# A change to a kernel

A Trainium2 kernel in raw Bass. Each change is traced through the code before it is run; then its result is given, and at the end why.

## The inputs

From the reference program:

~~~python
D_MODEL = 2048
BATCH = 1
SEQ = 512
DEPTH = 1
DEC_BATCH = 8
DEC_SEQ = 1
PAST_LEN = 4096
PAGE_SIZE = 128
GROUP_WIDTH = D_MODEL // 4
SSD_WIDTH = GROUP_WIDTH
SSD_HEAD_DIM = 64
SSD_HEADS = SSD_WIDTH // SSD_HEAD_DIM
SSD_GROUPS = 2
SSD_STATE = 64
SSD_CONV = 4
SSD_CHUNK = 128
XBC_WIDTH = SSD_WIDTH + 2 * SSD_GROUPS * SSD_STATE
S5_WIDTH = GROUP_WIDTH
S5_CH = 16
S5_GROUPS = S5_WIDTH // S5_CH
S5_STATE = 64
SC_WIDTH = GROUP_WIDTH
SC_CONV = 3
POOL_WIDTH = GROUP_WIDTH
POOL_WINDOWS = (2, 4, 8, 16)
POOL_GROUP = POOL_WIDTH // len(POOL_WINDOWS)
POOL_HIST = max(POOL_WINDOWS) - 1
N_MEM = 256
XA_HEADS = 4
XA_HEAD_DIM = D_MODEL // XA_HEADS
D_FF = 4 * D_MODEL
EPS = 1e-6
IN_SPLIT_SIZES = (SSD_WIDTH, XBC_WIDTH, SSD_HEADS, S5_WIDTH, SC_WIDTH, SC_WIDTH, SC_WIDTH, POOL_WIDTH)
IN_WIDTH = sum(IN_SPLIT_SIZES)
kernel_name = 'hymba_ssd_s5_conv_pool_step'
~~~

The reference program's inputs, by name, type and shape:

~~~text
x_prompt: float32 [1, 512, 2048]
x_sample: float32 [8, 1, 2048]
mem_prompt: float32 [1, 256, 2048]
state_ssd_conv: float32 [1, 8, 3, 768]
state_ssd: float32 [1, 8, 8, 64, 64]
state_s5_re: float32 [1, 8, 32, 64]
state_s5_im: float32 [1, 8, 32, 64]
state_sconv: float32 [1, 8, 2, 512]
state_pool: float32 [1, 8, 15, 512]
cache_mem_k: float32 [1, 8, 256, 4, 512]
cache_mem_v: float32 [1, 8, 256, 4, 512]
norm_mix_g: float32 [1, 2048]
w_in: float32 [1, 2048, 3848]
ssd_conv_w: float32 [1, 4, 768]
ssd_conv_b: float32 [1, 768]
ssd_dt_bias: float32 [1, 8]
ssd_a_log: float32 [1, 8]
ssd_d: float32 [1, 8]
s5_lam_re: float32 [1, 32, 64]
s5_lam_im: float32 [1, 32, 64]
s5_log_dt: float32 [1, 32]
s5_b_re: float32 [1, 32, 64, 16]
s5_b_im: float32 [1, 32, 64, 16]
s5_c_re: float32 [1, 32, 16, 64]
s5_c_im: float32 [1, 32, 16, 64]
s5_d: float32 [1, 512]
s5_w_glu: float32 [1, 512, 512]
s5_b_glu: float32 [1, 512]
sc_conv_w: float32 [1, 3, 512]
pool_w: float32 [1, 4, 128, 128]
pool_scale: float32 [1, 512]
mix_out_g: float32 [1, 2048]
w_out: float32 [1, 2048, 2048]
norm_xa_g: float32 [1, 2048]
norm_mem_g: float32 [1, 2048]
w_q: float32 [1, 2048, 2048]
w_k: float32 [1, 2048, 2048]
w_v: float32 [1, 2048, 2048]
w_o: float32 [1, 2048, 2048]
norm_mlp_g: float32 [1, 2048]
w_up: float32 [1, 2048, 8192]
w_down: float32 [1, 8192, 2048]
final_norm_g: float32 [2048]
~~~

## The kernel

This version passes the check below. Parts that the changes do not touch are left out, as marked.

~~~python
from contextlib import ExitStack
import numpy as np
import concourse.bass as bass
from concourse import mybir
from concourse.alu_op_type import AluOpType as ALU
F32 = mybir.dt.float32
F32R = mybir.dt.float32r
ACT = mybir.ActivationFunctionType
AX = mybir.AxisListType
P = 128
D = 2048
KT = D // P
SEQ = 512
# ... lines 14 to 19 stand in the diff
DFF = 4 * D
EPS = 1e-6
NH = 8
HD = 64
CH = 128
NC = SEQ // CH
NST = 16
# ... lines 27 to 43 left out
NCH = SEQ // LC
# ... lines 45 to 49 left out
FIRST = (0, 2, 1, 3)
# ... lines 51 to 75 left out
    def __call__(self, ins, sem=None):
        sem = sem or self.own
        ins.then_inc(sem, 1)
        self.n[sem] = self.n.get(sem, 0) + 1
        at = self.n[sem]
# ... lines 81 to 91 left out
def build(nc, io, consts_ap, outs):
# ... lines 93 to 95 left out
    xscr = nc.dram_tensor("xscr", [P, KT, TOK], F32, kind="Internal").ap()
# ... lines 97 to 102 left out
    R_H = base
    R_A = R_H + KT * TOK * 4
    R_B = R_A + 2 * KT * TOK * 4
    R_W = R_B + 2 * KT * TOK * 4
    R_S = R_W + 10 * 4096
    here = {"at": R_S}
    def at(name, shape, off, dt=F32):
        return nc.alloc_sbuf_tensor_at(name, shape, dt, offset=off)
    def small(name, shape, dt=F32):
        n = 4
        for s in shape[1:]:
            n *= s
        t = at(name, shape, here["at"], dt)
        here["at"] += (n + 31) // 32 * 32
        assert here["at"] <= 229344, here["at"]
        return t
    ctx = ExitStack()
    with ctx:
        def sem(name):
            return ctx.enter_context(nc.semaphore(name))
        h = at("h", [P, KT, TOK], R_H)
        xT = at("xT", [P, KT, TOK], R_H)
        y = at("y", [P, KT, TOK], R_H)
        LO = KT * TOK * 4
        xh = at("xh", [P, KT, TOK], R_A, F32R)
        xl = at("xl", [P, KT, TOK], R_A + LO, F32R)
# ... lines 129 to 139 left out
        raw = at("raw", [P, 2, 1024], R_W)
        whi = at("whi", [P, 4, 1024], R_W + 8192, F32R)
        wlo = at("wlo", [P, 4, 1024], R_W + 8192 + 16384, F32R)
        xnat = at("xnat", [P, 5, D], R_B)
        mnat = at("mnat", [P, 2, D], R_B + 32768)
        msq = at("msq", [P, D], R_B + 24576)
# ... lines 146 to 151 stand in the diff
        plnat = at("plnat", [NS * PH, GW], R_H + 16640 + 5120)
        memh = at("memh", [P, KT, NMEM], R_B, F32R)
        meml = at("meml", [P, KT, NMEM], R_B + 16384, F32R)
        dte = at("dte", [NH, 3, TOK], R_H + 16640)
# ... lines 156 to 175 left out
        turn = at("turn", [P, 2, NST, NCH], R_H + 23808)
# ... lines 177 to 224 left out
        idn = small("idn", [P, P])
        ones = small("ones", [P, P])
        causal = small("causal", [P, P])
        mks = small("mks", [P, 112])
        gains = small("gains", [P, 6, KT])
# ... lines 230 to 233 left out
        dtb = small("dtb", [NH, 4])
        rB = small("rB", [P, TOK])
        po = at("po", [P, XAD], here["at"])
        ssq = small("ssq", [P, TOK])
# ... lines 238 to 247 stand in the diff
        plS = small("plS", [P, 4, NS])
        h0 = small("h0", [P, 2, NST, NS])
        sde = small("sde", [NH, 8])
        scn = small("scn", [P, 4, 10])
        cvt = small("cvt", [P, 6, 11])
        plt = small("plt", [P, 4, 23])
        s5o = small("s5o", [P, 2, NS + 1, NST])
        rmem = small("rmem", [P, 8])
# ... lines 256 to 261 stand in the diff
        prs = small("prs", [NS, NMEM])
        selq = small("selq", [48, NS], F32R)
        ssc = small("ssc", [P, 2, NS])
        rT = small("rT", [P, 8])
# ... lines 266 to 269 left out
        aux = ctx.enter_context(nc.psum_tensor("aux", [P, 4, 512], F32))
        s = Signals()
        s.cst_in = sem("cst_in")
        s.gain_in = sem("gain_in")
# ... lines 274 to 284 left out
        s.xs_st = sem("xs_st")
        s.raw0 = sem("raw0")
        s.raw1 = sem("raw1")
        s.w_hi = sem("w_hi")
        s.w_lo = sem("w_lo")
        s.pe_unit = sem("pe_unit")
        s.tile_free = sem("tile_free")
        s.x_tr = sem("x_tr")
        s.x_ev = sem("x_ev")
        s.split_hi = sem("split_hi")
        s.split_lo = sem("split_lo")
        s.sq_done = sem("sq_done")
        s.ss_done = sem("ss_done")
# ... lines 298 to 305 stand in the diff
        s.st_ev = sem("st_ev")
# ... lines 307 to 313 stand in the diff
        s.s5_ask = sem("s5_ask")
        s.s5_mm = sem("s5_mm")
# ... lines 316 to 345 left out
        s.cst2_in = sem("cst2_in")
# ... lines 347 to 426 left out
        s.pool_own = sem("pool_own")
        raw_rdy = (s.raw0, s.raw1)
        x_in = (s.x_in0, s.x_in1, s.x_in2, s.x_in3)
# ... lines 430 to 436 left out
        def halves(t):
            return t.rearrange("p (a b) -> p a b", a=2)
# ... lines 439 to 463 left out
        ctx.enter_context(nc.allow_non_contiguous_dma(reason="small parameters and states"))
        block = ctx.enter_context(nc.Block())
# ... lines 466 to 479 stand in the diff
                                            C_U5 + P * (slot // 2):C_U5 + P * (slot // 2) + P]).then_inc(raw_rdy[pos % 2], 16)
            def load(T, slot, src, shape):
                sp.wait_ge(s.w_hi, 4 * T + (slot - 1))
                sp.wait_ge(s.w_lo, 4 * T + (slot - 1))
                dst = raw[:, slot % 2, :].rearrange("p (k n) -> p k n", n=shape)
                sp.dma_start(dst, src).then_inc(raw_rdy[slot % 2], 16)
# ... lines 486 to 490 left out
            def dma(out, in_, sm):
                sp.dma_start(out, in_).then_inc(sm, 16)
# ... lines 493 to 502 stand in the diff
            dma(dwt[:], kp(io["w_in"])[:, :, C_DT:C_DT + NH], s.cst2_in)
            dma(dtb[:, 0:1], io["ssd_dt_bias"].rearrange("(h a) -> h a", a=1), s.cst2_in)
            dma(dtb[:, 1:2], io["ssd_a_log"].rearrange("(h a) -> h a", a=1), s.cst2_in)
# ... lines 506 to 509 left out
            sp.wait_ge(s.s5_y, 4)
            for i in range(2):
                sp.dma_start(mnat[:, i, :], io["mem"][P * i:P * i + P, :]).then_inc(s.mem_in, 16)
# ... lines 513 to 521 left out
            def load_piece(hd, i):
                n = 16 * hd + i
                kv, b = i // NS, i % NS
                if n >= 4:
                    j = n - 4
                    if (j % 16) < NS:
                        sp.wait_ge(s.ss_ev, NS * (j // 16) + j % 16 + 1)
                    else:
                        sp.wait_ge(s.spv, 2 * (j // 16) + (j % 16 - NS) // 4 + 1)
                else:
                    sp.wait_ge(s.split_lo, 32 + 16)
                src = io["cache_k" if kv == 0 else "cache_v"][b].rearrange("(m p) n -> p m n", p=P)
                sp.dma_start(piece[:, n % 4, :, :], src[:, :, XAD * hd:XAD * hd + XAD]).then_inc(pc_in[n % 4], 16)
# ... lines 535 to 573 left out
            for c in range(4):
                sp.wait_ge(s.f_nat, taken(5 * c + 5, True))
                sp.wait_ge(s.f_dve, taken(5 * c + 5, False))
# ... lines 577 to 579 left out
            sp.wait_ge(s.out_st, 16 * N_OUT)
        @block.gpsimd
        def _(pool):
            step = Steps(pool, s.pool_own)
            def lo_unit(T, slot):
                pool.wait_ge(s.w_hi, 4 * T + slot + 1)
                pool.tensor_tensor(wlo[:, slot, :], raw[:, slot % 2, :], whi[:, slot, :].bitcast(F32),
                                   ALU.subtract).then_inc(s.w_lo, 1)
            def lo_first(pos):
                pool.wait_ge(s.w_hi, pos + 1)
                pool.tensor_tensor(wlo[:, FIRST[pos], :], raw[:, pos % 2, :], whi[:, FIRST[pos], :].bitcast(F32),
                                   ALU.subtract).then_inc(s.w_lo, 1)
# ... lines 592 to 605 stand in the diff
                    pool.wait_ge(s.s5_dv, 1)
                else:
# ... lines 608 to 623 left out
            for k in range(12):
                pool.wait_ge(s.oh_hi, k + 1)
                pool.tensor_tensor(ol[:, k, :], q[:, k, :], oh[:, k, :].bitcast(F32), ALU.subtract).then_inc(s.oh_lo, 1)
# ... lines 627 to 629 left out
        def _(act):
            step = Steps(act, s.act_own)
            def hi_units(first, last, T0=T_KV):
                for g in range(first, last):
# ... lines 634 to 636 left out
                    act.activation(whi[:, slot, :], raw[:, slot % 2, :], ACT.Copy).then_inc(s.w_hi, 1)
            def hi_first(pos):
                act.wait_ge(raw_rdy[pos % 2], 16 * (pos // 2 + 1))
                act.activation(whi[:, FIRST[pos], :], raw[:, pos % 2, :], ACT.Copy).then_inc(s.w_hi, 1)
            def hi_turn(T):
                hi_slots(T, range(4))
            def hi_slots(T, slots):
                for slot in slots:
                    act.wait_ge(raw_rdy[slot % 2], 32 * T + 16 * (slot // 2 + 1))
                    act.wait_ge(s.pe_unit, 4 * T + (slot - 3))
                    act.activation(whi[:, slot, :], raw[:, slot % 2, :], ACT.Copy).then_inc(s.w_hi, 1)
# ... lines 648 to 657 stand in the diff
                rows(20 + 16 * i, 16, io[g].rearrange("(i h) n -> i (h n)", h=2))
            rows(52, 24, io["ssd_conv_w"].rearrange("j (k p) -> (j k) p", p=P))
            rows(76, 6, io["ssd_conv_b"].rearrange("(k p) -> k p", p=P))
# ... lines 661 to 672 stand in the diff
                act.wait_ge(s.row_tr, 2)
                t = lin[:, 2, 0:106]
                for out, src in ((s5p[:, 5, :], t[:, 0:16]), (c4[:, 0, :], t[:, 16:20]),
                                 (s5p[:, 3:5, :].rearrange("p a b -> p (a b)"), t[:, 20:52]),
                                 (cvw[:].rearrange("p k j -> p j k"), t[:, 52:76].rearrange("p (j k) -> p j k", j=4)),
                                 (cvb[:], t[:, 76:82]),
# ... lines 679 to 701 stand in the diff
            def turned(t):
                return t.rearrange("p (j k) -> p k j", j=LC)
            def lanes(t):
                return t.rearrange("(g c) n -> c g n", c=16)
            def turn_u(f):
# ... lines 707 to 709 left out
                step(act.activation(turned(up[:, f % 2, 0:SEQ]), chunked(u5[:, f, 0:SEQ]), ACT.Copy))
                step(act.activation(up[:, f % 2, SEQ:TOK], u5[:, f, SEQ:TOK], ACT.Copy))
# ... lines 712 to 727 stand in the diff
            dma(scnat[:], io["state_sconv"], s.st_in)
            dma(plnat[:], io["state_pool"], s.st_in)
            act.wait_ge(s.s5_ask, 1)
            act.activation(s5p[:, 5, :], s5p[:, 5, :], ACT.Exp).then_inc(s.s5_act, 1)
            act.wait_ge(s.s5_ask, 2)
# ... lines 733 to 748 stand in the diff
            def s5_weights(f):
                act.wait_ge(s.s5_mm, mm_n(f, 1))
                for c in range(2):
                    act.activation(etw[:, c, :, :].rearrange("p a b -> p (a b)"), aux[:, c, :], ACT.Copy).then_inc(s.s5_ac, 1)
                act.wait_ge(s.s5_mm, mm_n(f, 2))
                act.wait_ge(s.fp_st, 16 * (f + 1))
                act.activation(fw[:], aux[:, 2, 0:P], ACT.Copy).then_inc(s.s5_ac, 1)
# ... lines 756 to 761 left out
            def s5_rows_out(f):
                if f >= 1:
                    act.wait_ge(s.ys_st, 144 * f)
                for i in range(2):
                    act.wait_ge(s.s5_mm, mm_n(f, 4 + i))
                    act.activation(yc[:, i:8:2, :], aux[:, 2 + i, 0:4 * NY].rearrange("p (a b) -> p a b", a=4),
                                   ACT.Copy).then_inc(s.s5_ac, 1)
# ... lines 769 to 782 left out
            def mem_rows(g):
                for k in range(4 * g, 4 * g + 4):
                    act.wait_ge(s.mem_tr, k + 1)
                    act.activation(memh[:, k, :], aux[:, k % 4, 0:NMEM], ACT.Copy,
                                   scale=gains[:, 3, k:k + 1]).then_inc(s.mem_hi, 1)
            def store_tile(t):
                act.wait_ge(s.tile_free, t + 1)
# ... lines 790 to 805 stand in the diff
                    if n == 51:
# ... lines 807 to 809 left out
                        act.activation(rmem[:, 2:4], rmem[:, 2:4], ACT.Sqrt).then_inc(s.mem_r, 1)
# ... lines 811 to 859 left out
            act.activation(cvt[:], xb[:, :, SEQ:SEQ + 11], ACT.Copy).then_inc(s.tails, 1)
# ... lines 861 to 910 left out
            def pool_tail(i):
                act.activation(plt[:, i, :], pu[:, i % 2, SEQ:PH + TOK], ACT.Copy).then_inc(s.tails, 1)
# ... lines 913 to 929 left out
            def norm_squares(j, ready, count):
                act.wait_ge(ready, count)
                for i in range(4):
                    act.wait_ge(s.ss_done, KT + 4 * j + max(i - 1, 0))
                    act.activation((sqt, hsq)[i % 2][:], y[:, 4 * NORM_ORDER[j] + i, :], ACT.Square).then_inc(s.sq_done, 1)
# ... lines 935 to 978 left out
            def mix_hi(k):
                act.activation(mixh[:, k, :], y[:, k, :], ACT.Copy).then_inc(s.split_hi, 1)
# ... lines 981 to 996 left out
            act.wait_ge(s.split_lo, KT + 8)
            dma(h[:, 8:16, :], xscr[:, 8:16, :], s.h_in)
            act.wait_ge(s.split_lo, KT + 12)
# ... lines 1000 to 1002 left out
            act.wait_ge(s.split_lo, 2 * KT)
# ... lines 1004 to 1016 left out
            def residual_pair(m, n, t, mo, g):
                for i in range(2):
                    act.wait_ge(s.tile_free, t + (i + 1))
                    act.wait_ge(s.ss_done, n + i)
                    src = flat(h)[:, bass.ds(TOK * (m + i), TOK)]
                    act.activation(flat(mo)[:, bass.ds(TOK * (m + i), TOK)], src, ACT.Copy,
                                   scale=gains[:, g, bass.ds(m + i, 1)]).then_inc(s.split_hi, 1)
                    act.activation(sqt[:], src, ACT.Square).then_inc(s.sq_done, 1)
# ... lines 1025 to 1036 left out
            def o_hi(first, last):
                for k in range(first, last):
                    act.activation(oh[:, k, :], q[:, k, :], ACT.Copy).then_inc(s.oh_hi, 1)
            for hd in range(XAH):
# ... lines 1041 to 1045 left out
                for tt in range(4):
# ... lines 1047 to 1050 left out
                    act.activation(pr[:], aux[:, 2, 0:NMEM], ACT.Exp, scale=SCALE,
                                   bias=smx[:, 1:2], accum_out=smx[:, 2:3]).then_inc(s.p_exp, 1)
# ... lines 1053 to 1063 left out
                act.activation(prs[:], aux[0:NS, 2, 0:NMEM], ACT.Exp, scale=SCALE, bias=smx[0:NS, 5:6],
                               accum_out=smx[0:NS, 6:7]).then_inc(s.sp_exp, 1)
# ... lines 1066 to 1070 left out
            for k in range(12, KT):
                act.wait_ge(s.o_ev, k + 1)
                act.activation(oh[:, k, 0:SEQ], q[:, k, 0:SEQ], ACT.Copy).then_inc(s.oh_hi, 1)
            act.wait_ge(s.so_ev, XAH)
            act.activation(oh[:, 12:KT, SEQ:TOK], q[:, 12:KT, SEQ:TOK], ACT.Copy).then_inc(s.oh_hi, 1)
# ... lines 1076 to 1079 left out
            def up_pair(c, p):
                hi_turn(16 * c + p + (T_MLP + 1))
                for i in range(2):
                    act.wait_ge(s.tile_free, 32 * c + 2 * p + (O_MLP + i + 1))
                    step(act.activation(hsq[:], upr[:], ACT.Square), s.up_sq)
                    act.activation(fh[:, bass.ds(2 * p + i, 1), :], hsq[:], ACT.Copy).then_inc(s.hid_hi, 1)
# ... lines 1086 to 1099 left out
            def last_pair(p):
                for i in range(2):
                    act.wait_ge(s.tile_free, 2 * p + (O_MLP + 32 * (N_CHUNK - 1) + 16 + i + 1))
                    act.wait_ge(s.ss_done, 2 * p + (4 * KT + i))
                    act.activation(sqt[:], flat(h)[:, bass.ds(TOK * (2 * p + i), TOK)], ACT.Square).then_inc(s.sq_done, 1)
# ... lines 1105 to 1108 left out
            act.wait_ge(s.inv_done, 8)
            act.activation(rT[:, 0:5], rT[:, 0:5], ACT.Sqrt).then_inc(s.r_ready, 1)
            act.wait_ge(s.r_ready, 8)
            for m, (c, t) in enumerate(turned_units):
                if by_act(m):
                    n = P if t < 4 else NS
                    act.wait_ge(s.f_tr, m + 1)
                    act.activation(ynat[0:n, t, 512 * c:512 * c + 512], turned_bank(m)[0:n, :], ACT.Copy,
                                   scale=rT[0:n, t:t + 1]).then_inc(s.f_nat, 1)
        @block.tensor
        def _(pe):
            step = Steps(pe, s.pe_own)
            def out_unit(T, i, half, t, hi, lo, ready, order):
# ... lines 1122 to 1124 left out
                pe.wait_ge(s.w_lo, 4 * T + slot + 1)
# ... lines 1126 to 1142 left out
            def token_sums(n, count):
                pe.wait_ge(s.ss_done, count)
# ... lines 1145 to 1147 left out
                mm.then_inc(s.stat_mm, 1)
            def token_spread(n):
                pe.wait_ge(s.r_ready, n + 1)
# ... lines 1151 to 1154 left out
                mm.then_inc(s.stat_mm, 1)
            def statistics(n, count, bank):
                pe.wait_ge(s.ss_done, count)
                for f in range(2):
                    mm = pe.matmul(aux[:, bank + f, 0:HALF], ones[:], ssq[:, HALF * f:HALF * f + HALF],
                                   start=True, stop=True)
                mm.then_inc(s.stat_mm, 1)
            pe.wait_ge(s.cst_in, 16)
            pe.wait_ge(s.gain_in, 16 * 8)
            pe.transpose(lin[:, 0, 0:96], grow[:], idn[0:96, 0:96]).then_inc(s.row_tr, 1)
# ... lines 1165 to 1181 stand in the diff
                    pe.wait_ge(s.w_lo, 2)
                if kk == 8:
                    pe.wait_ge(s.w_lo, 4)
                if kk >= 0:
                    pe.wait_ge(s.split_lo, kk + 1)
                    for i in range(2):
# ... lines 1188 to 1190 left out
                        for part, (w, m) in enumerate(((wh, xh), (wh, xl), (wl, xh))):
                            for f in range(2):
                                mm = pe.matmul(lin[:, 2 * i + f, 0:HALF], w, m[:, kk, HALF * f:HALF * f + HALF],
                                               start=(kk == 0 and part == 0), stop=(kk == KT - 1 and part == 2))
                        if kk == 7 and i == 0:
# ... lines 1196 to 1209 stand in the diff
                pe.wait_ge(s.pool_own, 1 + 6 * (f + 1))
                pe.wait_ge(s.s5_dv, dv_n(f, 1))
# ... lines 1212 to 1249 left out
            def kv_units(first, last):
                for g in range(first, last):
# ... lines 1252 to 1255 left out
                    pe.wait_ge(s.w_lo, 4 * T_KV + g + 1)
                    for j in range(2):
                        kk = 2 * u + j
# ... lines 1259 to 1264 left out
            def keys(hd):
                pe.wait_ge(s.kh_in, 16 * hd + 16)
                if hd == 0:
                    pe.wait_ge(s.inv_done, 6)
# ... lines 1269 to 1275 left out
            def o_part(i, half, first, last):
                slot = i + 2 * half
                if first % 8 == 0:
                    pe.wait_ge(s.w_lo, 4 * T_O + slot + 1)
# ... lines 1280 to 1298 left out
            def attention(hd):
# ... lines 1300 to 1388 left out
                else:
                    keys(hd + 1)
# ... lines 1391 to 1400 stand in the diff
                pe.transpose(aux[:, 0, 144 + 16 * i:160 + 16 * i], scnat[:, P * i:P * i + P], idn[0:16, 0:16])
            for i in range(4):
                pe.matmul(aux[:, 0, 208 + 8 * i:216 + 8 * i], plnat[:, P * i:P * i + P],
                          mks[0:NS * PH, 16 + 8 * i:24 + 8 * i], start=True, stop=True)
            for c in range(2):
                for st in range(NST):
                    mm = pe.transpose(aux[:, 1, 128 * c + 8 * st:128 * c + 8 * st + 8],
# ... lines 1408 to 1414 stand in the diff
                    mm = pe.transpose(aux[:, c, P * f:P * f + P], cexp[:, c, f, :, :].rearrange("p a b -> p (a b)"), idn[:])
            mm.then_inc(s.s5_mm, 1)
# ... lines 1417 to 1594 left out
            def final_sums():
                pe.wait_ge(s.ss_done, 5 * KT)
# ... lines 1597 to 1599 left out
                mm.then_inc(s.stat_mm, 1)
# ... lines 1601 to 1617 left out
        def _(v):
            step = Steps(v, s.dve_own)
            def tt(out, a, b, op, sm=None):
                step(v.tensor_tensor(out, a, b, op), sm)
            def ts(out, a, s1, s2=None, op0=ALU.mult, op1=None, sm=None):
                if op1 is None:
                    step(v.tensor_scalar(out, a, s1, None, op0), sm)
                else:
                    step(v.tensor_scalar(out, a, s1, s2, op0, op1), sm)
            def stt(out, a, sc, b, op0, op1, sm=None):
                step(v.scalar_tensor_tensor(out=out, in0=a, scalar=sc, in1=b, op0=op0, op1=op1), sm)
            def cp(out, a, sm=None):
                step(v.tensor_copy(out, a), sm)
            def inverse(n, width, bank):
                v.wait_ge(s.stat_mm, stat_n(n))
                ts(halves(rB[:]), aux[:, bank:bank + 2, 0:HALF], 1.0 / width, EPS, ALU.mult, ALU.add)
                step(v.reciprocal(rB[:], rB[:]), s.inv_done)
            def token_inverse(n):
                v.wait_ge(s.stat_mm, stat_n(n))
                ts(rT[:, 0:4], aux[:, 3, 64:68], 1.0 / GW, EPS, ALU.mult, ALU.add)
# ... lines 1638 to 1658 stand in the diff
                    out = u5[:, t, :]
                elif t < 6:
                    out = (sqt[:], ssq[:])[t % 2]
                else:
                    if t >= 8:
                        v.wait_ge(pj[t % 2], 16 * ((t - 4) // 2))
                    out = stg[:, t % 2, :]
                tt(halves(out), lin_tile(t % 2), halves(rB[:]), ALU.mult, s.tile_free)
            evict_u(0)
            evict_u(1)
            step(v.memset(uc[:].rearrange("p a b -> p (a b)"), 0.0), s.pair_ev)
            step(v.memset(hc[:].rearrange("p a b c -> p (a b c)"), 0.0))
# ... lines 1671 to 1676 stand in the diff
            for k in range(9):
                ts(ang[:, 3, k, :], sm[:, 1, :], float(2 ** k))
# ... lines 1679 to 1698 left out
            tt(sm[:, 5, :], sm[:, 5, :], sm[:, 2, :], ALU.mult)
            tt(sm[:, 6, :], s5p[:, 2, :], lr, ALU.mult)
# ... lines 1701 to 1707 stand in the diff
            for (x1, x2, op), out in (((fr, fi, ALU.subtract), 0), ((fi, fr, ALU.add), 1)):
                tt(btmp[:, 0, :, :], br, x1, ALU.mult)
                tt(btmp[:, 1, :, :], bi, x2, ALU.mult)
                tt(b2[:, out, :, :], btmp[:, 0, :, :], btmp[:, 1, :, :], op)
                for hh in range(2):
                    ts(bexp[:, out, :, hh, :], b2[:, out, :, :], mks[:, 2 + hh:3 + hh])
# ... lines 1714 to 1722 stand in the diff
                for k in range(steps):
                    n = 1 << k
                    c = ang[:, 2, k0 + k, :].unsqueeze(2).to_broadcast([P, NST, n])
                    sn = ang[:, 1, k0 + k, :].unsqueeze(2).to_broadcast([P, NST, n])
                    r, i = tabl[:, 0, :, 0:n], tabl[:, 1, :, 0:n]
                    t = etmp[:, :, 0:n]
                    tt(tabl[:, 0, :, n:2 * n], r, c, ALU.mult)
                    tt(t, i, sn, ALU.mult)
                    tt(tabl[:, 0, :, n:2 * n], tabl[:, 0, :, n:2 * n], t, ALU.subtract)
                    tt(tabl[:, 1, :, n:2 * n], r, sn, ALU.mult)
                    tt(t, i, c, ALU.mult)
                    tt(tabl[:, 1, :, n:2 * n], tabl[:, 1, :, n:2 * n], t, ALU.add)
# ... lines 1735 to 1750 left out
                tt(t, i, pr_, ALU.mult)
                tt(apow[:, 1, :, n:2 * n], apow[:, 1, :, n:2 * n], t, ALU.add)
# ... lines 1753 to 1761 stand in the diff
            cp(scS[:].rearrange("p a b -> p (a b)"), aux[:, 0, 144:208])
            cp(plS[:].rearrange("p a b -> p (a b)"), aux[:, 0, 208:240])
            cp(h0[:].rearrange("p c a b -> p (c a b)"), aux[:, 1, 0:256], s.st_ev)
            v.wait_ge(s.s5_mm, 1)
            for hh in range(2):
                r = slice(64 * hh, 64 * hh + 64)
                src = aux[r, 0:2, :].rearrange("p c (i h k) -> p c i h k", h=2, k=16)[:, :, :, hh, :]
                cp(c2[r, :, :, :], src, s.s5_dv if hh else None)
# ... lines 1770 to 1781 stand in the diff
                tt(o0, xr, zr, ALU.mult)
# ... lines 1783 to 1826 left out
            def s5_y(f):
                v.wait_ge(s.y5_in, 16 * f + 16)
                jk, kj = "p (j k) -> p k j", "p (k j) -> p k j"
                stt(y[:, 4 + f, 0:SEQ].rearrange(kj, j=LC), u5[:, f, 0:SEQ].rearrange(kj, j=LC), c4[:, 1, f:f + 1],
                    y5[:, 0:SEQ].rearrange(jk, j=LC), ALU.mult, ALU.add)
                stt(y[:, 4 + f, SEQ:TOK], u5[:, f, SEQ:TOK], c4[:, 1, f:f + 1], y5[:, SEQ:TOK],
# ... lines 1833 to 1839 stand in the diff
                    v.wait_ge(s.mem_hi, k + 1)
                    stt(meml[:, k, :], aux[:, k % 4, 0:NMEM], gains[:, 3, k:k + 1], memh[:, k, :].bitcast(F32),
                        ALU.mult, ALU.subtract, s.mem_lo)
# ... lines 1843 to 1852 left out
            def softplus(part):
# ... lines 1854 to 1866 left out
                if part == 3:
                    tt(dt, dt, z, ALU.mult)
                    ts(dtr[:], dtr[:], 0.0, None, ALU.max)
# ... lines 1870 to 1875 stand in the diff
                    s5_weights(S5_C.index(n - 1) + 1)
# ... lines 1877 to 1932 left out
            src = aux[:, 0, 0:128].rearrange("p (c j h) -> p c j h", c=NC, j=4)
# ... lines 1934 to 1950 left out
            def pool_rows(i, w):
# ... lines 1952 to 1956 left out
                src, dst = u, a
                for d in range(i + 1):
                    sh, lo = 1 << d, PH - (w - (2 << d))
                    tt(dst[:, lo:n], src[:, lo:n], src[:, lo - sh:n - sh], ALU.add)
                    src, dst = dst, (b if dst is a else a)
# ... lines 1962 to 1978 left out
            def norm_sum(j):
                if j > 0:
                    v.wait_ge(s.stat_mm, stat_n(j))
                for i in range(4):
                    v.wait_ge(s.sq_done, KT + 4 * j + i + 1)
# ... lines 1984 to 1987 left out
            def norm_apply(j):
                v.wait_ge(s.stat_mm, stat_n(j + 1) + 1)
# ... lines 1990 to 2059 left out
            v.wait_ge(s.y_mm, NH + 1)
# ... lines 2061 to 2065 left out
            def mix_lo(n):
                k = OUT_ORDER[n]
                v.wait_ge(s.split_hi, KT + n + 1)
# ... lines 2069 to 2088 left out
            def residual_pair(T, m, n, lo, g, done=(2, 4), final=False):
                for i in range(2):
# ... lines 2091 to 2094 left out
                    if lo is not None:
                        v.wait_ge(s.split_hi, n + (i + 1))
# ... lines 2097 to 2116 left out
            def split_samples(hd):
                src = q[:, 4 * hd:4 * hd + 4, SEQ:TOK].unsqueeze(2).to_broadcast([P, 4, 2, NS])
# ... lines 2119 to 2268 left out
def kernel(**inputs):
# ... lines 2270 to 2272 left out
    arrays, io = {}, {}
    for name, shape in _IN.items():
        a = np.ascontiguousarray(inputs[name]).reshape(shape)
        arrays["in_" + name] = a
        io[_SHORT.get(name, name)] = nc.dram_tensor("in_" + name, shape, mybir.dt.from_np(a.dtype), kind="ExternalInput").ap()
# ... lines 2278 to 2283 left out
~~~

## The check

Each version is built for the chip and then run in the instruction-level simulator with its race detector on. The run must end, and the outputs must be finite and agree with the reference within bounds. A version can fail by a data race, a semaphore race, a deadlock, NaN or inf, wrong values, a read of memory that it has not written, or a refusal by the build. The simulator fills memory that was never written with NaN and refuses most reads of bytes that still belong to an earlier tile.

## Change 1, to the kernel above

~~~diff
--- before.py
+++ after.py
@@ -14,6 +14,7 @@
 NS = 8
 TOK = SEQ + NS
 HALF = TOK // 2
+LAST = SEQ - HALF - P
 NMEM = 256
 GW = 512
 GT = GW // P
@@ -146,6 +147,9 @@
         grow = at("grow", [6 * KT, P], R_B + 57344)
         prow = at("prow", [106, P], R_B + 57344 + 512)
         pair2 = at("pair2", [20, 2], R_B + 57344 + 1024)
+        xsq = at("xsq", [P, 2, 512], R_B + 41088)
+        xsr = at("xsr", [P, 4, 512], R_B + 45184)
+        dw32 = at("dw32", [P, KT, 32], R_B + 63712)
         s5nat = at("s5nat", [NS, 2, D], R_H)
         cvnat = at("cvnat", [24, 768], R_H + 16640)
         scnat = at("scnat", [16, GW], R_H + 16640 + 3072)
@@ -238,10 +242,9 @@
         SQT = here["at"]
         sqt = small("sqt", [P, TOK])
         upr = at("upr", [P, TOK], here["at"])
+        dtp = at("dtp", [P, TOK], here["at"])
         dtr = small("dtr", [NH, TOK])
         dwt = small("dwt", [P, KT, NH])
-        dwh = small("dwh", [P, KT, NH], F32R)
-        dwl = small("dwl", [P, KT, NH], F32R)
         DEAD = here["at"]
         convS = small("convS", [P, 6, 24])
         scS = small("scS", [P, 4, 16])
@@ -256,6 +259,7 @@
         s5p = small("s5p", [P, 8, NST])
         smx = small("smx", [P, 16])
         hsq = at("hsq", [P, TOK], here["at"])
+        xss = at("xss", [P, 5, 4], here["at"])
         xrow = at("xrow", [40, 384], here["at"])
         yrow = at("yrow", [NS, GW], here["at"])
         pr = small("pr", [P, NMEM])
@@ -298,8 +302,7 @@
         s.stat_mm = sem("stat_mm")
         s.inv_done = sem("inv_done")
         s.r_ready = sem("r_ready")
-        s.dt_hi = sem("dt_hi")
-        s.dt_lo = sem("dt_lo")
+        s.dt_w = sem("dt_w")
         s.dt_mm = sem("dt_mm")
         s.dt_ev = sem("dt_ev")
         s.st_tr = sem("st_tr")
@@ -307,7 +310,7 @@
         s.mem_tr = sem("mem_tr")
         s.mem_hi = sem("mem_hi")
         s.mem_lo = sem("mem_lo")
-        s.mem_sq = sem("mem_sq")
+        s.row_sq = sem("row_sq")
         s.mem_inv = sem("mem_inv")
         s.mem_r = sem("mem_r")
         s.s5_act = sem("s5_act")
@@ -466,14 +469,17 @@
         @block.sync
         def _(sp):
             def load_tokens(c):
-                sp.dma_start(xnat[:, 0:4, 512 * c:512 * c + 512],
-                             io["x_prompt"].rearrange("(t p) n -> p t n", p=P)[:, :, 512 * c:512 * c + 512]).then_inc(x_in[c], 16)
+                w = slice(512 * c, 512 * c + 512)
+                sp.dma_start(xnat[:, 0:2, w], io["x_prompt"][0:2 * P, w].rearrange("(t p) n -> p t n", p=P)).then_inc(x_in[c], 16)
+                sp.dma_start(xnat[:, 2, w], io["x_prompt"][HALF:HALF + P, w]).then_inc(x_in[c], 16)
+                sp.dma_start(xnat[0:LAST, 3, w], io["x_prompt"][HALF + P:SEQ, w]).then_inc(x_in[c], 16)
             load_tokens(0)
-            sp.dma_start(xnat[0:NS, 4, :], io["x_sample"]).then_inc(x_in[0], 16)
+            sp.dma_start(xnat[0:4, 4, :], io["x_prompt"][2 * P:HALF, :]).then_inc(x_in[0], 16)
+            sp.dma_start(xnat[32:32 + NS, 4, :], io["x_sample"]).then_inc(x_in[0], 16)
             def load_first(pos):
                 if pos >= 2:
                     sp.wait_ge(s.w_hi, pos - 1)
-                    sp.wait_ge(s.w_lo, pos - 1)
+                    sp.wait_ge(s.w_lo, 2)
                 slot = FIRST[pos]
                 sp.dma_start(raw[:, pos % 2, :].rearrange("p (k n) -> p k n", n=P),
                              kp(io["w_in"])[:, 8 * (slot % 2):8 * (slot % 2) + 8,
@@ -493,10 +499,10 @@
             load_first(0)
             load_first(1)
             load_tokens(1)
+            load_tokens(2)
+            load_tokens(3)
             load_first(2)
             load_first(3)
-            load_tokens(2)
-            load_tokens(3)
             dma(ones[:], consts_ap[:, 128:256], s.cst2_in)
             dma(causal[:], consts_ap[:, 256:384], s.cst2_in)
             dma(mks[:], consts_ap[:, 384:496], s.cst2_in)
@@ -592,14 +598,9 @@
             def lo_turn(T):
                 for slot in range(4):
                     lo_unit(T, slot)
-            step(pool.memset(ssq[:], 0.0))
-            lo_first(0)
-            lo_first(1)
-            for k in range(KT):
-                pool.wait_ge(s.sq_done, k + 1)
-                step(pool.tensor_tensor(ssq[:], ssq[:], sqt[:], ALU.add), s.ss_done)
-                if k < 2:
-                    lo_first(2 + k)
+            step(pool.memset(dw32[:].rearrange("p k n -> p (k n)"), 0.0))
+            for pos in (0, 2, 3):
+                lo_first(pos)
             def input_weights(f):
                 w = slice(4 * f, 4 * f + 4)
                 if f == 0:
@@ -648,10 +649,10 @@
             def dma(out, in_, sm):
                 act.dma_start(out, in_).then_inc(sm, 16)
             dma(idn[:], consts_ap[:, 0:128], s.cst_in)
+            dma(pair2[0:16, :], io["s5_log_dt"].rearrange("(i h) -> i h", h=2), s.gain_in)
+            dma(pair2[16:20, :], io["ssd_d"].rearrange("(i h) -> i h", h=2), s.gain_in)
             for i, g in enumerate(("norm_mix_g", "mix_out_g", "norm_xa_g", "norm_mem_g", "norm_mlp_g", "final_norm_g")):
                 dma(grow[KT * i:KT * i + KT, :], io[g].rearrange("(k p) -> k p", p=P), s.gain_in)
-            dma(pair2[0:16, :], io["s5_log_dt"].rearrange("(i h) -> i h", h=2), s.gain_in)
-            dma(pair2[16:20, :], io["ssd_d"].rearrange("(i h) -> i h", h=2), s.gain_in)
             def rows(at_, n, src):
                 dma(prow[at_:at_ + n, :], src, s.par_in)
             for i, g in enumerate(("s5_lam_re", "s5_lam_im")):
@@ -661,12 +662,21 @@
             rows(82, 12, io["sc_conv_w"].rearrange("j (k p) -> (j k) p", p=P))
             for i, g in enumerate(("s5_d", "s5_b_glu", "pool_scale")):
                 rows(94 + 4 * i, 4, io[g].rearrange("(k p) -> k p", p=P))
-            def split_tile(n, k, src, g):
-                act.activation(mov[n // KT][:, k, :], src, ACT.Copy, scale=gains[:, g, k:k + 1]).then_inc(s.split_hi, 1)
-                if n >= 1:
-                    act.wait_ge(s.ss_done, n)
-                act.activation(sqt[:], src, ACT.Square).then_inc(s.sq_done, 1)
-            mov = {0: xh}
+            def x_hi(k):
+                act.wait_ge(s.x_ev, k + 1)
+                act.activation(xh[:, k, :], xT[:, k, :], ACT.Copy, scale=gains[:, 0, k:k + 1]).then_inc(s.split_hi, 1)
+            def x_squares(m):
+                c, t = m // 4, m % 4
+                w, n = slice(512 * c, 512 * c + 512), (LAST if t == 3 else P)
+                if t == 0:
+                    act.wait_ge(x_in[c], 16 * (5 if c == 0 else 3))
+                if m >= 2:
+                    act.wait_ge(s.sq_done, m - 1)
+                act.activation(xsq[0:n, m % 2, :], xnat[0:n, t, w], ACT.Square,
+                               accum_out=xss[0:n, t, c:c + 1]).then_inc(s.sq_done, 1)
+                if t == 3:
+                    for r in (slice(0, 4), slice(32, 32 + NS)):
+                        act.activation(xsr[r, c, :], xnat[r, 4, w], ACT.Square, accum_out=xss[r, 4, c:c + 1]).then_inc(s.row_sq, 1)
             act.wait_ge(s.row_tr, 1)
             step(act.activation(gains[:].rearrange("p a b -> p (a b)"), lin[:, 0, 0:96], ACT.Copy))
             def parameters():
@@ -679,23 +689,30 @@
                                  (scw[:].rearrange("p k j -> p j k"), t[:, 82:94].rearrange("p (j k) -> p j k", j=3)),
                                  (c4[:, 1:4, :].rearrange("p a b -> p (a b)"), t[:, 94:106])):
                     act.activation(out, src, ACT.Copy).then_inc(s.par_ev, 1)
-            parameters()
-            for k in range(KT):
-                for pos in ((0, 1), (2,), (3,))[k] if k < 3 else ():
-                    hi_first(pos)
-                if k == 12:
-                    act.wait_ge(s.cst2_in, 96)
-                    act.activation(dwh[:], dwt[:], ACT.Copy).then_inc(s.dt_hi, 1)
-                act.wait_ge(s.x_ev, k + 1)
-                split_tile(k, k, xT[:, k, :], 0)
-            act.wait_ge(s.x_ev, KT)
-            dma(xscr, xT[:], s.xs_st)
             def root(n):
                 act.wait_ge(s.inv_done, n + 1)
-                t = rT[:, 0:5] if 1 <= n <= 4 else rB[:]
+                t = rT[:, 0:5] if n <= 4 else rB[:]
                 act.activation(t, t, ACT.Sqrt).then_inc(s.r_ready, 1)
-            hi_slots(1, (0,))
-            root(0)
+            hi_first(0)
+            hi_first(1)
+            for k in range(KT):
+                x_hi(k)
+                if k == 0:
+                    parameters()
+                if 1 <= k <= 8:
+                    x_squares(2 * k - 2)
+                    x_squares(2 * k - 1)
+                if k in (4, 5):
+                    hi_first(k - 2)
+                if k % 4 == 3 and k < 15:
+                    act.wait_ge(s.x_ev, k + 1)
+                    dma(xscr[:, k - 3:k + 1, :], xT[:, k - 3:k + 1, :], s.xs_st)
+                if k == 11:
+                    root(0)
+                if k == 13:
+                    hi_slots(1, (0,))
+            act.wait_ge(s.x_ev, KT)
+            dma(xscr[:, 12:16, :], xT[:, 12:16, :], s.xs_st)
             hi_slots(1, (1, 2, 3))
             def chunked(t):
                 return t.rearrange("p (k j) -> p k j", j=LC)
@@ -712,16 +729,19 @@
                 dma(su[f], up[:, f % 2, :], s.su_st)
             turn_u(0)
             turn_u(1)
+            hi_slots(2, (0,))
             act.wait_ge(s.pair_ev, 2)
             dma(fpad.rearrange("f p n -> p f n")[:, :, 0:112], uc[:].rearrange("p a b -> p (a b)")[:, 0:448].rearrange("p (f n) -> p f n", f=4), s.fp_st)
             act.wait_ge(s.x_tr, KT)
+            act.wait_ge(s.sq_done, KT)
+            act.wait_ge(s.row_sq, 8)
             for i, g in enumerate(("s5_b_re", "s5_b_im")):
                 dma(bnat[:, i, :, :], io[g].rearrange("(i h) n k -> (h n) i k", h=2), s.s5_in)
             for i, g in enumerate(("s5_c_re", "s5_c_im")):
                 dma(cnat[:, i, :, :], io[g].rearrange("(f g) k n -> (g k) f n", f=4), s.s5_in)
-            act.wait_ge(s.xs_st, 16)
-            act.wait_ge(s.ss_done, KT)
-            act.wait_ge(s.split_lo, KT)
+            hi_slots(2, (1,))
+            act.wait_ge(s.xs_st, 64)
+            act.wait_ge(s.dt_mm, 1)
             for i, g in enumerate(("state_s5_re", "state_s5_im")):
                 dma(s5nat[:, i, :], io[g], s.st_in)
             dma(cvnat[:], io["state_ssd_conv"], s.st_in)
@@ -733,16 +753,20 @@
             act.activation(s5p[:, 0, :], sm[:, 0, :], ACT.Exp).then_inc(s.s5_act, 1)
             for i in range(3):
                 act.activation(sm[:, 10 + i, :], sm[:, 0, :], ACT.Exp, scale=float(2 << i)).then_inc(s.s5_act, 1)
+            hi_slots(2, (2,))
             act.wait_ge(s.s5_ask, 3)
             act.activation(ang[:, 1, :, :], ang[:, 0, :, :], ACT.Sin).then_inc(s.s5_act, 1)
             act.activation(ang[:, 2, :, :], ang[:, 0, :, :], ACT.Sin, scale=0.5).then_inc(s.s5_act, 1)
-            hi_turn(2)
             turn_u(2)
+            hi_slots(2, (3,))
             turn_u(3)
+            hi_slots(3, (0,))
             act.wait_ge(s.su_st, 64)
             act.wait_ge(s.fp_st, 16)
             su2 = su.rearrange("f p n -> (f p) n")
             for i in range(LC):
+                if i == 4:
+                    hi_slots(3, (1,))
                 dma(uc[16 * i:16 * i + 16, :, 0:NCH], lanes(su2)[:, :, NCH * (LC - 1 - i):NCH * (LC - i)], s.uc_in)
             dma(uc[112:128, :, NCH + 1:NY], lanes(su2)[:, :, SEQ:TOK], s.uc_in)
             dma(uc[0:16, :, NY:NU], lanes(su2)[:, :, SEQ:TOK], s.uc_in)
@@ -790,16 +814,17 @@
                 src = stg[:, t % 2, :] if t >= 6 else (sqt[:], ssq[:])[t % 2]
                 dma(uscr[in_row(t):in_row(t) + P, :], src, pj[t % 2])
             def hi_s5(T):
-                for slot in range(4):
+                for slot in range(2 if T == 3 else 0, 4):
                     n = 4 * (T - 2) + slot
                     hi_slots(T, (slot,))
-                    if n % 2 == 1:
+                    if n % 2 == 1 or n == 6:
                         store_tile(2 + (n - 1) // 2)
                     s5_act(n - 3)
                     if n == 48:
                         act.wait_ge(s.mem_in, 32)
+                        step.n[s.row_sq] = 8
                         for i in range(2):
-                            step(act.activation(msq[:], mnat[:, i, :], ACT.Square, accum_out=rmem[:, i:i + 1]), s.mem_sq)
+                            step(act.activation(msq[:], mnat[:, i, :], ACT.Square, accum_out=rmem[:, i:i + 1]), s.row_sq)
                         mem_rows(0)
                     if n == 50:
                         mem_rows(1)
@@ -1165,17 +1190,29 @@
             for k in range(KT + 2):
                 if k < KT:
                     if k % 4 == 0:
-                        pe.wait_ge(x_in[k // 4], 16 if k else 32)
+                        pe.wait_ge(x_in[k // 4], 48 if k else 80)
                     if k == 2:
                         pe.wait_ge(s.par_in, 16 * N_ROWS)
                         pe.wait_ge(s.pair_ev, 1)
                         pe.transpose(lin[:, 2, 0:106], prow[:], idn[0:106, 0:106]).then_inc(s.row_tr, 1)
                     if k >= 2:
-                        pe.wait_ge(s.x_ev, k - 1)
-                    b = 2 * (k % 2)
-                    for i in range(4):
-                        pe.transpose(aux[:, b, P * i:P * i + P], xnat[:, i, P * k:P * k + P], idn[:])
-                    pe.transpose(aux[:, b + 1, 0:NS], xnat[0:NS, 4, P * k:P * k + P], idn[0:NS, 0:NS]).then_inc(s.x_tr, 1)
+                        pe.wait_ge(s.split_lo, k - 1)
+                    b, w = 2 * (k % 2), slice(P * k, P * k + P)
+                    pe.transpose(aux[:, b, 0:P], xnat[:, 0, w], idn[:])
+                    pe.transpose(aux[:, b, P:2 * P], xnat[:, 1, w], idn[:])
+                    pe.transpose(aux[:, b, 2 * P:HALF], xnat[0:4, 4, w], idn[0:4, 0:4])
+                    pe.transpose(aux[:, b + 1, 0:P], xnat[:, 2, w], idn[:])
+                    pe.transpose(aux[:, b + 1, P:P + LAST], xnat[0:LAST, 3, w], idn[0:LAST, 0:LAST])
+                    pe.transpose(aux[:, b + 1, P + LAST:HALF], xnat[32:32 + NS, 4, w], idn[32:32 + NS, 32:32 + NS]).then_inc(s.x_tr, 1)
+                if k == KT:
+                    pe.wait_ge(s.r_ready, 1)
+                    pe.wait_ge(s.split_lo, KT - 1)
+                    for o, r, t in ((aux[:, 0, 0:P], slice(0, P), 0), (aux[:, 0, P:2 * P], slice(0, P), 1),
+                                    (aux[:, 0, 2 * P:HALF], slice(0, 4), 4), (aux[:, 1, 0:P], slice(0, P), 2),
+                                    (aux[:, 1, P:P + LAST], slice(0, LAST), 3),
+                                    (aux[:, 1, P + LAST:HALF], slice(32, 32 + NS), 4)):
+                        mm = pe.matmul(o, rT[r, t:t + 1].to_broadcast([r.stop - r.start, P]), idn[r, r], start=True, stop=True)
+                    mm.then_inc(s.stat_mm, 1)
                 kk = k - 2
                 if kk == 0:
                     pe.wait_ge(s.par_ev, 7)
@@ -1196,14 +1233,13 @@
                             mm.then_inc(s.pe_unit, 1)
                         if kk == 15:
                             mm.then_inc(s.pe_unit, i + 1)
-            pe.wait_ge(s.cst2_in, 96)
-            statistics(0, KT, 2)
-            pe.wait_ge(s.dt_lo, 1)
-            for kk in range(KT):
-                for n, (w, m) in enumerate(((dwh, xh), (dwh, xl), (dwl, xh))):
-                    for f in range(2):
-                        mm = pe.matmul(aux[0:NH, f, 0:HALF], w[:, kk, :], m[:, kk, HALF * f:HALF * f + HALF],
-                                       start=(kk == 0 and n == 0), stop=(kk == KT - 1 and n == 2))
+            pe.wait_ge(s.dt_w, 1)
+            for i in range(4):
+                for f in range(2):
+                    for j in range(4):
+                        kk = 4 * i + j
+                        mm = pe.matmul(aux[32 * j:32 * j + 32, 2 + f, 0:HALF], dw32[:, kk, :], xT[:, kk, HALF * f:HALF * f + HALF],
+                                       start=(i == 0), stop=(i == 3))
             mm.then_inc(s.dt_mm, 1)
             pair(1, 2, xh, xl)
             def s5_weights(f):
@@ -1391,10 +1427,15 @@
                 sample_values(1)
             def w_in_unit(n):
                 out_unit(2 + n // 4, n // 2 % 2, n % 2, 4 + n // 2, xh, xl, None, range(KT))
-            for n in range(4):
+            w_in_unit(0)
+            pe.wait_ge(s.dt_ev, 1)
+            pe.wait_ge(s.cst2_in, 96)
+            for f in range(2):
+                mm = pe.matmul(aux[0:NH, 2 + f, 0:HALF], mks[:, 4:12], dtp[:, HALF * f:HALF * f + HALF], start=True, stop=True)
+            mm.then_inc(s.dt_mm, 1)
+            for n in range(1, 4):
                 w_in_unit(n)
             pe.wait_ge(s.st_in, 80)
-            pe.wait_ge(s.dt_ev, 1)
             for i in range(6):
                 pe.transpose(aux[:, 0, 24 * i:24 * i + 24], cvnat[:, P * i:P * i + P], idn[0:24, 0:24])
             for i in range(4):
@@ -1408,7 +1449,7 @@
                                       s5nat[:, c, P * st:P * st + P], idn[0:NS, 0:NS])
             mm.then_inc(s.st_tr, 1)
             pe.wait_ge(s.s5_ask, 4)
-            pe.wait_ge(s.inv_done, 1)
+            pe.wait_ge(s.dt_ev, 2)
             pe.wait_ge(s.st_ev, 1)
             for c in range(2):
                 for f in range(4):
@@ -1638,21 +1679,34 @@
                 ts(rT[0:NS, 4:5], aux[0:NS, 3, 68:69], 1.0 / GW, EPS, ALU.mult, ALU.add)
                 step(v.reciprocal(rT[:, 0:5], rT[:, 0:5]), s.inv_done)
             v.wait_ge(s.gain_in, 16 * 8)
+            step(v.memset(xss[:].rearrange("p t c -> p (t c)"), 0.0))
             cp(prow[0:20, :].rearrange("r (h n) -> r h n", h=2), pair2[:].unsqueeze(2).to_broadcast([20, 2, 64]), s.pair_ev)
+            v.wait_ge(s.w_hi, 2)
+            v.tensor_tensor(wlo[:, FIRST[1], :], raw[:, 1, :], whi[:, FIRST[1], :].bitcast(F32), ALU.subtract).then_inc(s.w_lo, 1)
+            def x_bank(k):
+                return aux[:, 2 * (k % 2):2 * (k % 2) + 2, 0:HALF]
             for k in range(KT + 1):
                 if k < KT:
                     v.wait_ge(s.x_tr, k + 1)
-                    cp(xT[:, k, 0:SEQ], aux[:, 2 * (k % 2), :])
-                    cp(xT[:, k, SEQ:TOK], aux[:, 2 * (k % 2) + 1, 0:NS], s.x_ev)
+                    cp(halves(xT[:, k, :]), x_bank(k), s.x_ev)
                 if k >= 1:
                     v.wait_ge(s.split_hi, k)
-                    stt(xl[:, k - 1, :], xT[:, k - 1, :], gains[:, 0, k - 1:k], xh[:, k - 1, :].bitcast(F32),
+                    stt(halves(xl[:, k - 1, :]), x_bank(k - 1), gains[:, 0, k - 1:k], halves(xh[:, k - 1, :].bitcast(F32)),
                         ALU.mult, ALU.subtract, s.split_lo)
-            step.n[s.ss_done] = KT
-            v.wait_ge(s.dt_hi, 1)
-            tt(dwl[:], dwt[:], dwh[:].bitcast(F32), ALU.subtract, s.dt_lo)
-            inverse(0, D, 2)
-            v.wait_ge(s.r_ready, 1)
+                if k == 9:
+                    v.wait_ge(s.sq_done, KT)
+                    v.wait_ge(s.row_sq, 8)
+                    v.tensor_reduce(rT[:, 0:5], xss[:], AX.X, ALU.add).then_inc(s.ss_done, KT)
+                    step.n[s.ss_done] = KT
+                    v.wait_ge(s.ss_done, KT)
+                    ts(rT[:, 0:5], rT[:, 0:5], 1.0 / D, EPS, ALU.mult, ALU.add)
+                    step(v.reciprocal(rT[:, 0:5], rT[:, 0:5]), s.inv_done)
+                if k == 12:
+                    v.wait_ge(s.cst2_in, 96)
+                    v.wait_ge(s.pool_own, 1)
+                    tt(dw32[:, :, 0:NH], dwt[:], gains[:, 0, :].unsqueeze(2).to_broadcast([P, KT, NH]), ALU.mult, s.dt_w)
+            v.wait_ge(s.stat_mm, 1)
+            cp(halves(rB[:]), aux[:, 0:2, 0:HALF])
             def evict_u(t):
                 v.wait_ge(s.pe_unit, 2 * t + 2)
                 if t < 4:
@@ -1671,6 +1725,9 @@
             v.wait_ge(s.cst2_in, 96)
             v.wait_ge(s.par_ev, 7)
             step(v.tensor_copy(sm[:, 23, :], s5p[:, 5, :]), s.s5_ask)
+            v.wait_ge(s.dt_mm, 1)
+            cp(halves(dtp[:]), aux[:, 2:4, 0:HALF], s.dt_ev)
+            evict_u(2)
             v.wait_ge(s.s5_act, 1)
             tt(sm[:, 0, :], s5p[:, 3, :], s5p[:, 5, :], ALU.mult, s.s5_ask)
             tt(sm[:, 1, :], s5p[:, 4, :], s5p[:, 5, :], ALU.mult)
@@ -1701,7 +1758,7 @@
             tt(sm[:, 7, :], sm[:, 4, :], li, ALU.mult)
             tt(sm[:, 6, :], sm[:, 6, :], sm[:, 7, :], ALU.subtract)
             tt(sm[:, 6, :], sm[:, 6, :], sm[:, 2, :], ALU.mult)
-            evict_u(2)
+            evict_u(3)
             v.wait_ge(s.s5_in, 64)
             fr, fi = (sm[:, i, :].unsqueeze(2).to_broadcast([P, NST, 16]) for i in (5, 6))
             br, bi = bnat[:, 0, :, :], bnat[:, 1, :, :]
@@ -1714,9 +1771,9 @@
             for c in range(2):
                 ts(cexp[:, c, :, :, :], cnat[:, c, :, :].unsqueeze(2).to_broadcast([P, 4, 2, 64]), -1.0 if c else 1.0,
                    sm=s.s5_ask if c else None)
-            evict_u(3)
-            v.wait_ge(s.dt_mm, 1)
-            tt(halves(dtr[:]), aux[0:NH, 0:2, 0:HALF], halves(rB[0:NH, :]), ALU.mult, s.dt_ev)
+            v.wait_ge(s.dt_mm, 2)
+            tt(halves(dtr[:]), aux[0:NH, 2:4, 0:HALF], halves(rB[0:NH, :]), ALU.mult, s.dt_ev)
+            evict_u(4)
             def doubling(tabl, k0, steps):
                 step(v.memset(tabl[:, 0, :, 0:1], 1.0))
                 step(v.memset(tabl[:, 1, :, 0:1], 0.0))
@@ -1753,9 +1810,6 @@
             for i in range(2):
                 cp(apow[:, i, :, LC], sm[:, 17 + i, :])
             cp(s5p[:, 6, :], sm[:, 12, :])
-            v.wait_ge(s.xs_st, 16)
-            doubling(turn, 3, 6)
-            evict_u(4)
             evict_u(5)
             v.wait_ge(s.st_tr, 1)
             cp(convS[:].rearrange("p a b -> p (a b)"), aux[:, 0, 0:144])
@@ -1770,12 +1824,13 @@
             so = s5o[:, :, 0:NS, :].rearrange("p c b i -> p c i b")
             sa, st_ = (s5p[:, 1 + i, :].unsqueeze(2).to_broadcast([P, NST, NS]) for i in range(2))
             t = etmp[:, :, 0:NS]
-            tt(so[:, 0], h0[:, 0, :, :], sa, ALU.mult)
-            tt(t, h0[:, 1, :, :], st_, ALU.mult)
-            tt(so[:, 0], so[:, 0], t, ALU.subtract)
-            tt(so[:, 1], h0[:, 0, :, :], st_, ALU.mult)
-            tt(t, h0[:, 1, :, :], sa, ALU.mult)
-            tt(so[:, 1], so[:, 1], t, ALU.add)
+            def state_steps():
+                tt(so[:, 0], h0[:, 0, :, :], sa, ALU.mult)
+                tt(t, h0[:, 1, :, :], st_, ALU.mult)
+                tt(so[:, 0], so[:, 0], t, ALU.subtract)
+                tt(so[:, 1], h0[:, 0, :, :], st_, ALU.mult)
+                tt(t, h0[:, 1, :, :], sa, ALU.mult)
+                tt(so[:, 1], so[:, 1], t, ALU.add)
             def product(out, x, z, shape, m, signs, sm):
                 (xr, xi), (zr, zi) = x, z
                 o0, o1 = out
@@ -1833,7 +1888,7 @@
                     ALU.mult, ALU.add, s.s5_y)
             def mem_rows(g):
                 if g == 0:
-                    v.wait_ge(s.mem_sq, 2)
+                    v.wait_ge(s.row_sq, 10)
                     ts(rmem[:, 2:4], rmem[:, 0:2], 1.0 / D, EPS, ALU.mult, ALU.add)
                     step(v.reciprocal(rmem[:, 2:4], rmem[:, 2:4]), s.mem_inv)
                 for k in range(4 * g, 4 * g + 4):
@@ -1870,6 +1925,11 @@
                     stt(dtr[:], dt, 2.0, dtr[:], ALU.mult, ALU.add)
             s5_weights(0)
             for n in range(4, 52):
+                if n == 5:
+                    v.wait_ge(s.xs_st, 64)
+                    doubling(turn, 3, 6)
+                if n == 8:
+                    state_steps()
                 if n in S5_B:
                     s5_states(S5_B.index(n))
                 if n - 1 in S5_C[0:3]:
~~~

### Trace

1. Hunks in order.
- `LAST` = 512-260-128 = 124.
- New overlays `xsq`, `xsr`, `dw32` in R_B. `dtp` lies over `dtr`, `xss` over `hsq`/`pr`; `dwh`/`dwl` are gone.
- `dt_hi`/`dt_lo` become `dt_w`; `mem_sq` becomes `row_sq`.
- Sync: token loads in three pieces plus two row pieces; `load_first` waits `w_lo` 2; order changed.
- Pool: the ssq sum is replaced by a `dw32` memset; `lo_first` for pos 0, 2, 3.
- Act: `x_hi`, `x_squares`, `root(0)` on `rT`, `xscr` stored in four, `hi_slots` earlier, `hi_s5` starting at slot 2 for T=3.
- PE: six transposes per k into two banks, spread matmuls into banks 0-1, fp32 dt matmuls into banks 2-3, then a fold through `mks[:, 4:12]`.
- DVE: `xl` taken from PSUM, statistics at k=9, `dw32` at k=12, evictions moved, `turn` and `state_steps` deferred.

2. Bytes in R_B (66560 long). `xnat` ends at 40960; `xsq` is 41088..45184; `xsr` 45184..53376; `grow`/`prow`/`pair2` 57344..58376; `dw32` 63712..65760. The printed early overlays are disjoint. `mnat` (32768..49152) is loaded after `s5_y` 4, long after the squares. Addresses of `bnat`, `cnat`, `uc`, `hc` are left out.

3. Token order. Bank b takes 128+128+4 = 260 columns: tokens 0..255, then 256..259 from `xnat[0:4, 4]`. Bank b+1 takes 260..387, 388..511 and 8 samples: 128+124+8 = 260. `cp(halves(xT[:, k, :]), x_bank(k))` keeps natural order. Sample rows start at partition 32 with `idn[32:40, 32:40]`, a legal row group. Could two narrow row tiles write one bank? K=4 at row 0 goes to bank b and K=8 at row 32 to bank b+1, so not among these.

4. Load counts. `x_in[0]`: 3+2 DMAs = 80; the others 48. PE waits `48 if k else 80` and Act waits 16*5 or 16*3. They match.

5. PSUM reuse. PE at k=2 waits `split_lo` 1, meaning `xl[0]` has read banks 0-1; at k=15 it waits 14, covering `xl[13]` on banks 2-3. At k=16 the spread waits `split_lo` 15, so `xl[14]` has left banks 0-1. The dt matmuls on banks 2-3 follow kk=15, which waits 16. DVE at iteration k needs `x_tr` k+1, whose transpose needs `xl[k-2]`, done one iteration earlier. No cycle.

6. Start-up order. Act does `x_hi(0)` and then `parameters()`, waiting for `row_tr` 2. PE issues that transpose at k=2 before its `split_lo` wait, needing `pair_ev` 1. DVE gives that before its `w_hi` 2 wait. PE then waits `par_ev` 7 before writing lin. This progresses.

7. Two engines now raise `w_lo`: does a wait become ambiguous? Pos 0 is Pool's, pos 1 DVE's. Pos 2 needs raw from `load_first(2)`, which waits `w_lo` 2, so value 2 is exactly {0,1}. Values 3 and 4 then come from Pool alone. The printed PE start-up waits are 2 and 4, and `load(1, 0)` waits 3. The ordering in `load_first` closes the question.

8. Squares. k=1..8 gives m=0..15. m=2 waits `sq_done` 1 before reusing `xsq` slot 0; m=15 waits 14. `row_sq` reaches 4*2 = 8. `xss` is zeroed before any `x_ev`, so the unwritten rows 124..127 and tile 4 gaps are 0. DVE at k=9 waits 16 and 8; Act's k=8 needs only `x_ev` 9. `then_inc(s.ss_done, KT)` on compute is unusual, yet `mm.then_inc(s.pe_unit, i + 1)` already increments by 2, and the total of 16 suits later waits of KT+.... The reciprocal gives `inv_done` 1, the root `r_ready` 1.

9. Spread. Broadcast `rT[r, t]` against `idn[r, r]` gives r(token) on all 128 partitions, in the column order of step 3. `stat_mm` rises once, as before. `rB` is copied before `dt_ev` 1, which PE awaits before reusing bank 0.

10. dt. `dw32` is zeroed (`pool_own` 1), then columns 0:8 get `dwt`*gain after `cst2_in` 96. Four column tiles at 32j each start at i=0 and stop at i=3. The Trainium skill clears written-bits per bank and quadrant, so the four groups do not disturb each other. `dtp` is written after `dt_mm` 1, read by the fold, and overwritten by `dtr` only after `dt_mm` 2. The fold's write to banks 2-3 waits `dt_ev` 1. It needs `mks[p, 4+n]` to select row n of each quadrant; a p%8 pattern would also do, since rows 8..31 are zero. The constant is left out.

11. Overwriting xT. Act's state DMAs wait `xs_st` 64 (four stores) and `dt_mm` 1. `dt_mm` 1 follows `split_lo` 16, which follows `split_hi` 16, so Act's own reads, DVE's writes and PE's reads are all behind it.

12. Later circular waits. `hi_slots(1,(0,))` needs `pe_unit` 1 from kk=7. `hi_slots(2,(0,))` needs 5, from pair(1,2). DVE evicts tile 2 after `dt_ev` 1; `w_in_unit(0)` then gets its lin tile and the fold runs. `evict_u(3)` gives the tile for unit 2. `evict_u(4)` follows `dt_mm` 2 and needs `pe_unit` 10 from unit 1, whose weights Act issues before its S5 waits. `hi_slots(3,(0,))` needs 9 and `(3,(1,))` 10; both come without the `uc` loads. No cycle in printed lines.

13. `hi_s5(3)` begins at n=6: tile 4 is stored at n=6 ((6-1)//2 = 2), tile 5 at n=7. The skipped calls are `s5_act(1)` and `(2)`, below the DVE loop's first n of 4; the body is left out. `row_sq` is set to 8, then 9 and 10 match `v.wait_ge(s.row_sq, 10)`.

14. `turn` is now built at n=5 and the `so` states at n=8. Their readers and `S5_B` are left out. `doubling` at n=5 precedes the `S5_B` test of the same trip. `state_steps` closes over `t`, `sa`, `so`; no printed line rebinds them.

15. Weighing: no printed line yields a fault. The riskiest new accesses are the fold through `mks[:, 4:12]`, whose contents are unseen, and the overwrite of `xT`, closed by `act.wait_ge(s.dt_mm, 1)`. The two-engine `w_lo` is closed by `sp.wait_ge(s.w_lo, 2)`. The forecast is a pass, with wrong values or an overlay race as the residual risk.

Verdict before the run: it passes the check (chance of passing: 70 in 100).

### Result

The version passed the check. It also gave the right result on a Trainium2 chip.

## Why change 1 passed

A near version failed with a semaphore race:

~~~text
SemaphoreRace: DVE (I-11872) waits for semaphore $117 w_lo >= 1, which can be met by Pool (I-1062) (incremented it to 1) and also by DVE (I-11870) (incremented it to 2): on hardware the wait may pass after either.
~~~

From that version to this one:

~~~diff
--- before.py
+++ after.py
@@ -664,7 +664,6 @@
                 rows(94 + 4 * i, 4, io[g].rearrange("(k p) -> k p", p=P))
             def x_hi(k):
-                act.wait_ge(s.x_tr, k + 1)
-                act.activation(halves(xh[:, k, :]), aux[:, 2 * (k % 2):2 * (k % 2) + 2, 0:HALF], ACT.Copy,
-                               scale=gains[:, 0, k:k + 1]).then_inc(s.split_hi, 1)
+                act.wait_ge(s.x_ev, k + 1)
+                act.activation(xh[:, k, :], xT[:, k, :], ACT.Copy, scale=gains[:, 0, k:k + 1]).then_inc(s.split_hi, 1)
             def x_squares(m):
                 c, t = m // 4, m % 4
@@ -1684,16 +1683,21 @@
             cp(prow[0:20, :].rearrange("r (h n) -> r h n", h=2), pair2[:].unsqueeze(2).to_broadcast([20, 2, 64]), s.pair_ev)
             v.wait_ge(s.w_hi, 2)
-            tt(wlo[:, FIRST[1], :], raw[:, 1, :], whi[:, FIRST[1], :].bitcast(F32), ALU.subtract, s.w_lo)
-            for k in range(KT):
-                src = aux[:, 2 * (k % 2):2 * (k % 2) + 2, 0:HALF]
-                v.wait_ge(s.x_tr, k + 1)
-                cp(halves(xT[:, k, :]), src, s.x_ev)
-                v.wait_ge(s.split_hi, k + 1)
-                stt(halves(xl[:, k, :]), src, gains[:, 0, k:k + 1], halves(xh[:, k, :].bitcast(F32)),
-                    ALU.mult, ALU.subtract, s.split_lo)
+            v.tensor_tensor(wlo[:, FIRST[1], :], raw[:, 1, :], whi[:, FIRST[1], :].bitcast(F32), ALU.subtract).then_inc(s.w_lo, 1)
+            def x_bank(k):
+                return aux[:, 2 * (k % 2):2 * (k % 2) + 2, 0:HALF]
+            for k in range(KT + 1):
+                if k < KT:
+                    v.wait_ge(s.x_tr, k + 1)
+                    cp(halves(xT[:, k, :]), x_bank(k), s.x_ev)
+                if k >= 1:
+                    v.wait_ge(s.split_hi, k)
+                    stt(halves(xl[:, k - 1, :]), x_bank(k - 1), gains[:, 0, k - 1:k], halves(xh[:, k - 1, :].bitcast(F32)),
+                        ALU.mult, ALU.subtract, s.split_lo)
                 if k == 9:
                     v.wait_ge(s.sq_done, KT)
                     v.wait_ge(s.row_sq, 8)
-                    step(v.tensor_reduce(rT[:, 0:5], xss[:], AX.X, ALU.add))
+                    v.tensor_reduce(rT[:, 0:5], xss[:], AX.X, ALU.add).then_inc(s.ss_done, KT)
+                    step.n[s.ss_done] = KT
+                    v.wait_ge(s.ss_done, KT)
                     ts(rT[:, 0:5], rT[:, 0:5], 1.0 / D, EPS, ALU.mult, ALU.add)
                     step(v.reciprocal(rT[:, 0:5], rT[:, 0:5]), s.inv_done)
~~~

The easiest break was `w_lo`, which two engines now raise. Pool's `lo_first(0)` and DVE's subtraction into `wlo[:, FIRST[1], :]` are unordered, so value 1 can come from either. In the code nothing printed waits for 1. `sp.wait_ge(s.w_lo, 2)` and PE's `pe.wait_ge(s.w_lo, 2)` need both. Pool's increment for position 2 comes only after `load_first(2)` has passed that wait.

The DVE line brings no wait on `w_lo` with it because it is a bare `v.tensor_tensor(...).then_inc(s.w_lo, 1)`.

The near version wrote it as `tt(..., s.w_lo)`. That goes through `step`, which counts only this engine's increments (`self.n[sem]`). The message shows the resulting wait: DVE (I-11872) on `w_lo >= 1`, which Pool (I-1062) can meet as well as DVE (I-11870). The rule behind the message is that, for a `>=` wait with increments of 1 as here, an increment which a wait did not count must be ordered after that wait or after the increments that it counted; Pool's is ordered after neither. The near version had the same `load_first` waits, so those alone do not suffice.

The other edits between the two versions, to `x_hi`, the DVE loop and `ss_done`, are not tied to this message. Harm from the early wait on a chip: not run.

The trace in hindsight. The forecast was right. Step 7 decided it: it asked whether two raisers make a `w_lo` wait ambiguous, and recounted correctly that value 2 is positions 0 and 1, with 3 and 4 from Pool alone. Steps 7 and 15 are incomplete in crediting "`sp.wait_ge(s.w_lo, 2)`" alone: the failing near version has it too. What also matters is that DVE's increment bypasses `step`, leaving no wait for 1; the trace never says so. Recounted and sound: 80 and 48, 260 columns per bank, `pe_unit` 5, 9 and 10, `row_sq` 8 then 10. Steps 2, 10, 13 and 14 left doubts on unprinted lines (overlays, `mks`, `s5_act`, readers of `turn`). The pass settles them for the check, and the correct chip result supports it.

To carry over. When work is moved so that a second engine increments a shared semaphore, list every wait on it, including those a helper such as `step` adds from its own engine's count. Each waited value must be reachable only by one fixed set of increments.
